# A change to a kernel

A Trainium2 kernel in raw Bass. Each change is traced through the code before it is run; then its result is given, and at the end why.

## The inputs

From the reference program:

~~~python
D_MODEL = 1024
BATCH = 1
SEQ = 2048
DEPTH = 1
DEC_BATCH = 8
DEC_SEQ = 8
PAST_LEN = 512
PAGE_SIZE = 128
D_ATTN = D_MODEL // 2
D_HGRN = D_MODEL - D_ATTN
D_MIX = D_ATTN + D_HGRN
A_HEADS = 4
A_DV = D_ATTN // A_HEADS
A_DQK = A_DV // 2
ROT_DIM = A_DQK // 4
ROPE_THETA = 500000.0
H_HEADS = 4
H_DK = D_HGRN // H_HEADS
H_DV = D_HGRN // H_HEADS
HGRN_CHUNK = 64
Q_BLOCK = 128
EPS = 1e-6
kernel_name = "hymba_diffattn_hgrn2_step"
_drawn_inputs = setup_inputs
def setup_inputs(seed: int = 0) -> dict:
    key = jax.random.key(seed)
    ks = jax.random.split(key, 20)
    n_pages = PAST_LEN // PAGE_SIZE
    n_used = DEC_BATCH * n_pages
    n_pool = n_used + max(1, n_used // 4)
    f32 = jnp.float32
    d_in = 2 * A_HEADS * 2 * A_DQK + A_HEADS * A_DV + D_ATTN + 2 * H_HEADS * H_DK + H_HEADS * H_DV + D_HGRN
    page_table = jax.random.permutation(ks[5], n_pool)[:n_used].reshape(DEC_BATCH, n_pages).astype(jnp.int32)
    return {
        "x_prompt": jax.random.normal(ks[0], (BATCH, SEQ, D_MODEL), f32),
        "x_sample": jax.random.normal(ks[1], (DEC_BATCH, DEC_SEQ, D_MODEL), f32),
        "cache_k": jax.random.normal(ks[2], (DEPTH, n_pool, PAGE_SIZE, A_HEADS, 2 * A_DQK), f32),
        "cache_v": jax.random.normal(ks[3], (DEPTH, n_pool, PAGE_SIZE, A_HEADS, A_DV), f32),
        "state_hgrn": 0.5 * jax.random.normal(ks[4], (DEPTH, DEC_BATCH, H_HEADS, H_DK, H_DV), f32),
        "page_table": page_table,
        "norm_g": 1.0 + 0.02 * jax.random.normal(ks[6], (DEPTH, D_MODEL), f32),
        "w_in": jax.random.normal(ks[7], (DEPTH, D_MODEL, d_in), f32) * D_MODEL ** -0.5,
        "q_norm_g": 1.0 + 0.02 * jax.random.normal(ks[8], (DEPTH, A_DQK), f32),
        "k_norm_g": 1.0 + 0.02 * jax.random.normal(ks[9], (DEPTH, A_DQK), f32),
        "lambda_q1": 0.1 * jax.random.normal(ks[10], (DEPTH, A_DQK), f32),
        "lambda_k1": 0.1 * jax.random.normal(ks[11], (DEPTH, A_DQK), f32),
        "lambda_q2": 0.1 * jax.random.normal(ks[12], (DEPTH, A_DQK), f32),
        "lambda_k2": 0.1 * jax.random.normal(ks[13], (DEPTH, A_DQK), f32),
        "subln_g": 1.0 + 0.02 * jax.random.normal(ks[14], (DEPTH, A_DV), f32),
        "hgrn_lb_logits": 0.1 * jax.random.normal(ks[15], (DEPTH + 1, H_HEADS * H_DK), f32),
        "hgrn_norm_g": 1.0 + 0.02 * jax.random.normal(ks[16], (DEPTH, H_DV), f32),
        "w_out": jax.random.normal(ks[17], (DEPTH, D_MIX, D_MODEL), f32) * D_MIX ** -0.5,
    }
def setup_inputs(seed=0):
    import zlib
    import numpy as np
    out = dict(_drawn_inputs(seed))
    spreads = {}
    factors = {'q_norm_g': 8.0,
     'lambda_q1': 200.0,
     'lambda_q2': 59.648,
     'subln_g': 138.518,
     'hgrn_norm_g': 103.83,
     'lambda_k2': 8.0}
    for name, (base, spread) in spreads.items():
        noise = np.random.default_rng([zlib.crc32(name.encode()), seed]).standard_normal(out[name].shape)
        drawn = base * np.exp(spread * noise) if base else spread * noise
        out[name] = __import__('jax').numpy.asarray(drawn.astype(out[name].dtype))
    for name, factor in factors.items():
        out[name] = (out[name] * factor).astype(out[name].dtype)
    return out
~~~

## The kernel

This version passes the check below. Parts that the changes do not touch are left out, as marked.

~~~python
from contextlib import ExitStack
import numpy as np
import concourse.bass as bass
from concourse import mybir
ALU = mybir.AluOpType
ACT = mybir.ActivationFunctionType
AX = mybir.AxisListType
F32 = mybir.dt.float32
F32R = mybir.dt.float32r
BF16 = mybir.dt.bfloat16
I32 = mybir.dt.int32
P = 128
# ... lines 13 to 16 left out
NP = SEQ // P
NT = NP + 1
GW = 512
NG = 8
H = 4
DQ = 64
DV = 128
# ... lines 24 to 51 left out
def after(eng, sem, count):
    if not isinstance(count, int) or count > 0:
        eng.wait_ge(sem, count)
# ... lines 55 to 81 left out
def level_views(ap, width):
    v = ap.rearrange("p (n two w) -> p n two w", two=2, w=width // 2)
    n = v.shape[1]
    ref = v[:, :, 0, width // 2 - 1:width // 2].broadcast_to([P, n, width // 2])
    return v[:, :, 0, :], v[:, :, 1, :], ref
def decay_differences(dve, b, lv, blocks, last, n0=0):
# ... lines 88 to 93 left out
    first = pair[:, :, 0:1].broadcast_to([P, pair.shape[1], 2])
# ... lines 95 to 98 left out
    end = run[:, :, last - 1:last].broadcast_to([P, run.shape[1], last])
# ... lines 100 to 108 left out
def leaf_products(dve, lv, q, k):
    n = q.shape[1]
    dve.tensor_tensor(lv[:, LEAF_Q:LEAF_QE + 1, :], lv[:, LEAF_Q:LEAF_QE + 1, :], q[:, None, :].broadcast_to([P, 2, n]), ALU.mult)
    return dve.tensor_tensor(lv[:, LEAF_K:LEAF_KD + 1, :], lv[:, LEAF_K:LEAF_KD + 1, :], k[:, None, :].broadcast_to([P, 2, n]), ALU.mult)
# ... lines 113 to 121 left out
def pass_projections(nc, io, keep, first):
    with ExitStack() as ctx:
        def sb(name, shape, dt=F32):
            return ctx.enter_context(nc.sbuf_tensor("h_" + name, shape, dt))
        def sem(name):
            return ctx.enter_context(nc.semaphore("h_" + name))
# ... lines 128 to 158 left out
        state = sb("state", [P, H, DV])
# ... lines 160 to 169 left out
        ng = sb("ng", [P, DV])
# ... lines 171 to 176 left out
        s = {n: sem(n) for n in (
# ... lines 178 to 183 left out
            "o_rs", "o_norm", "o_g", "o_out")}
        s["w_staged"] = [sem(f"w_staged{b}") for b in range(PIECES)]
        s["proj"] = [sem(f"proj{g}") for g in range(8)]
        for n in ("xs_load", "x2_store", "x2_load", "store_q"):
            s[n] = [sem(f"{n}{p}") for p in range(2)]
# ... lines 189 to 197 left out
        def _(sp):
# ... lines 199 to 243 left out
            def broadcast(name):
                return io[name].partition_broadcast(P).rearrange("p a b -> p (a b)")
# ... lines 246 to 270 left out
            sp.dma_start(ng[:, :], broadcast("hgrn_norm_g")).then_inc(s["consts"], 16)
# ... lines 272 to 313 left out
            def store(t):
                sp.wait_ge(s["o_out"], t + 1)
                sp.dma_start(io["mr_s"][t * P:(t + 1) * P, :], o_out).then_inc(s["store"], 16)
            for t in range(2, NT):
                again(t)
                if t >= 3:
                    store(t - 3)
            store(NP - 2)
# ... lines 322 to 333 left out
            store(NP - 1)
# ... lines 335 to 341 left out
        def _(pool):
            def scale_x(t):
                pool.wait_ge(s["xs_load"][t % 2], 16 * (t // 2 + 1))
                pool.tensor_tensor(xs[t % 2], xs[t % 2], wg[:, :, None].broadcast_to([P, KD, P]), ALU.mult).then_inc(s["x_scaled"], 1)
            def rotate(t):
                n, q = place[t], qk[:, t % 2]
                pool.wait_ge(s["qk_norm"], 2 * n + 2)
                pool.tensor_tensor(q.rearrange("p (a h) d -> p a h d", a=2), q.rearrange("p (a h) d -> p a h d", a=2),
                                   qkg[:, :, None, :].broadcast_to([P, 2, 8, DQ]), ALU.mult).then_inc(s["qk_g"], 1)
                pool.wait_ge(s["qk_g"], n + 1)
                tile = rope[:, t:t + 1, :]
                cc = tile[:, :, 0:2 * HALF].broadcast_to([P, 16, 2 * HALF])
                lo = tile[:, :, 2 * HALF:3 * HALF].broadcast_to([P, 16, HALF])
                hi = tile[:, :, 3 * HALF:4 * HALF].broadcast_to([P, 16, HALF])
# ... lines 356 to 382 left out
            def gated_at_the_end(t, pt):
                g3 = gate[:, pt].rearrange("p (h v) -> p h v", h=H)
                pool.wait_ge(s["gate"], t + 1)
                pool.tensor_tensor(g3, g3, ng[:, None, :].broadcast_to([P, H, DV]), ALU.mult).then_inc(s["o_g"], 1)
                pool.wait_ge(s["o_g"], t + 1)
                pool.wait_ge(s["o_norm"], t + 1)
                pool.tensor_tensor(o_out, o_out, gate[:, pt], ALU.mult).then_inc(s["o_out"], 1)
            def gated(t, pt):
                pool.wait_ge(s["o_norm"], t + 1)
                o3 = o_out.rearrange("p (h v) -> p h v", h=H)
                pool.tensor_tensor(o3, o3, ng[:, None, :].broadcast_to([P, H, DV]), ALU.mult).then_inc(s["o_g"], 1)
                pool.wait_ge(s["o_g"], t + 1)
# ... lines 395 to 402 left out
        def _(act):
# ... lines 404 to 560 left out
            def o_stats(t):
                act.wait_ge(s["av"], 4 * t + 4)
                after(act, s["store"], 16 * t)
                act.activation(o_out, ops.rearrange("p h v -> p (h v)"), ACT.Square).then_inc(s["o_sq"], 1)
                act.wait_ge(s["o_ss"], t + 1)
                act.activation(oss[:, 1], oss[:, 0], ACT.Sqrt, bias=eps[:, 0:1], scale=1.0 / DV).then_inc(s["o_root"], 1)
# ... lines 567 to 603 left out
        def _(dve):
# ... lines 605 to 632 left out
            def norm_qk(t):
# ... lines 634 to 640 left out
                for g in range(2):
                    dve.tensor_tensor(qk[:, p, 8 * g:8 * g + 8], bank[g + 4 * p].rearrange("p (a b) -> p a b", b=DQ),
                                      ss[:, 2, 8 * g:8 * g + 8, None].broadcast_to([P, 8, DQ]), ALU.mult).then_inc(s["qk_norm"], 1)
            def forget_and_map_constants():
# ... lines 645 to 647 left out
                dve.tensor_tensor(lbt[:, 3:5], lbt[:, 0:2], lbt[:, 2, None, :].broadcast_to([P, 2, H]), ALU.subtract).then_inc(s["lb"], 1)
# ... lines 649 to 657 left out
                dve.tensor_tensor(lbt[:, 3:5], lbt[:, 3:5], lbt[:, 5, None, :].broadcast_to([P, 2, H]), ALU.mult).then_inc(s["lb"], 1)
# ... lines 659 to 747 left out
            def o_norm(t):
                o3 = o_out.rearrange("p (h v) -> p h v", h=H)
                dve.wait_ge(s["o_sq"], t + 1)
                dve.tensor_reduce(oss[:, 0], o3, AX.X, ALU.add).then_inc(s["o_ss"], 1)
# ... lines 752 to 754 left out
                dve.tensor_tensor(o3, ops, oss[:, 2, :, None].broadcast_to([P, H, DV]), ALU.mult).then_inc(s["o_norm"], 1)
# ... lines 756 to 797 left out
        def _(pe):
# ... lines 799 to 880 left out
            def out_rows(t, pt, h):
# ... lines 882 to 886 left out
                pe.matmul(ops[:, h, :], att[:, h % 2], v_tok[:, pt, h * DV:(h + 1) * DV], start=True, stop=False)
# ... lines 888 to 895 left out
            def gains(t, pt):
                pe.wait_ge(s["kd_tok"], t + 1)
                pe.wait_ge(s["qT"], t + 2)
                for h in range(H):
                    mm = pe.matmul(tps[:, h, :], kd_tok[:, h * P:(h + 1) * P], v_tok[:, pt, h * DV:(h + 1) * DV],
# ... lines 901 to 940 left out
TILES = list(range(1, NP, 2)) + list(range(NP - 2, -1, -2))
def pass_attention(nc, io, keep, first, ahead):
    with ExitStack() as ctx:
        def sb(name, shape, dt=F32):
            return ctx.enter_context(nc.sbuf_tensor("p_" + name, shape, dt))
        def sem(name):
            return ctx.enter_context(nc.semaphore("p_" + name))
# ... lines 948 to 950 left out
        buf, landed = ahead
        K_hi, K_lo = (sb(n, [P, H, SEQ], F32R) for n in ("K_hi", "K_lo"))
        V = sb("V", [P, NP, H * DV])
        raw_rows, left = first
        qk_in = [raw_rows[:, r * GW:(r + 1) * GW] for r in range(3)] + [sb("qk_in", [P, GW])[:, :]]
        Q_hi = [sb(f"Q_hi{p}", [P, H, P], F32R) for p in range(2)]
        Q_lo = [sb(f"Q_lo{p}", [P, H, P], F32R) for p in range(2)]
        sc = [sb(f"scores{m}", [P, 4 - m, SEQ]) for m in range(2)]
        WT = sb("WT", [P, 2, 4, P])
        added = sb("added", [P, 5 * P])
        mx = sb("mx", [P, 2, 2, 4])
        nmx = sb("nmx", [P, 2, 2])
        ls = sb("ls", [P, 2, 2, H])
        rl = sb("rl", [P, H])
        coef = sb("coef", [P, H])
        r0 = sb("r0", [P, H])
        ob = sb("ob", [P, 2, H * DV])
        sps = [ps(f"sps{n}", [P, 512]) for n in range(4)]
        tps = [ps(f"tps{n}", [P, 4, P]) for n in range(2)]
        ops = [ps(f"ops{n}", [P, H, DV]) for n in range(2)]
        s = {n: sem(n) for n in ("v_load0", "v_load1", "v_load2", "v_load3", "mask_load", "zero", "hi",
# ... lines 972 to 978 stand in the diff
        place = {i: u for u, i in enumerate(TILES)}
        chunks = [[(c, min(512, (i + 1) * P - c)) for c in range(0, (i + 1) * P, 512)] for i in TILES]
        raw, tile_raw = [], {}
        for u, i in enumerate(TILES):
            new = [("k", t) for t in range(max((-1, *TILES[:u])) + 1, i + 1)] + [("q", i)]
            tile_raw[u] = range(len(raw), len(raw) + len(new))
            raw += new
        def prepared(n):
            u, h = divmod(n, H)
            return tile_raw[u + 1][h - 1:h] if h and u + 1 < NP else ()
        raw_use, first_sc, first_wt, n_use, n_wt = {}, {}, {}, 0, 0
        for r in tile_raw[0]:
            raw_use[r] = n_use
            n_use += 1
        for n in range(n_heads):
            u, h = divmod(n, H)
            for r in prepared(n):
                raw_use[r] = n_use
# ... lines 997 to 999 left out
            n_wt += len(chunks[u])
        first_wt[n_heads] = n_wt
        def n_chunks(n):
            return len(chunks[n // H]) if 0 <= n < n_heads else 0
        def width(n):
            return (TILES[n // H] + 1) * P
        def split_out(r):
            kind, t = raw[r]
            if kind == "k":
                return K_hi[:, :, t * P:(t + 1) * P], K_lo[:, :, t * P:(t + 1) * P]
            p = place[t] % 2
            return Q_hi[p][:, :, :], Q_lo[p][:, :, :]
        @block.sync
        def _(sp):
            def load(r):
                if r >= 4:
                    sp.wait_ge(s["sps_full"], raw_use[r - 4] + 1)
                kind, t = raw[r]
# ... lines 1018 to 1024 stand in the diff
            sp.wait_ge(s["left_tiles"], 16 * NP)
            sp.wait_ge(s["left_tail"], 96)
            sp.dma_start(added[:, 4 * P:5 * P], io["causal"]).then_inc(s["mask_load"], 16)
            load(3)
            load_v(0)
            def output_loads():
                for i in range(2):
                    sp.dma_start(buf["mr"][:, i], io["mr_s"][i * P:(i + 1) * P, :]).then_inc(landed["mr_load"][i], 16)
                    sp.dma_start(buf["ga"][:, i], io["ga_s"][i * P:(i + 1) * P, :]).then_inc(landed["ga_load"][i], 16)
                for n in range(4):
                    ks, cols = w_piece(n)
                    sp.dma_start(w_stage_of(buf["S"])[:, n], io["w_out"].rearrange("(k p) n -> p k n", p=P)[:, ks, cols])\
                      .then_inc(landed["w_load"][n], 16)
            at = 4
            for u in range(NP):
                if u == NP - 4:
                    output_loads()
                if 1 <= u < 4:
                    load_v(u)
                while at < len(raw) and at - 4 <= tile_raw[u][-1]:
                    load(at)
                    at += 1
# ... lines 1047 to 1054 stand in the diff
            pool.wait_ge(s["left_tail"], 96)
            pool.memset(added[:, 0:4 * P], 0.0).then_inc(s["zero"], 1)
        @block.scalar
        def _(act):
            def split_hi(r):
                k = raw_use[r]
                act.wait_ge(s["sps_full"], k + 1)
                kind, t = raw[r]
                if kind == "q" and place[t] >= 2:
                    act.wait_ge(s["sps_full"], first_sc[H * (place[t] - 1)])
                act.activation(split_out(r)[0], sps[k % 4][:, :].rearrange("p (h t) -> p h t", h=H), ACT.Copy).then_inc(s["hi"], 1)
            def exp_row(n, m):
                u, h = divmod(n, H)
                act.wait_ge(s["neg_max"], n + 1)
                row = sc[m][:, n % (4 - m), 0:width(n)]
                act.activation(row, row, ACT.Exp, bias=nmx[:, n % 2, m:m + 1],
                               accum_out=ls[:, u % 2, m, h:h + 1]).then_inc(s["exp"], 1)
            def weights_out(n, c):
# ... lines 1073 to 1095 left out
        def _(dve):
# ... lines 1097 to 1114 left out
                                                 ALU.add, ALU.max, mx[:, n % 2, m, c:c + 1]).then_inc(s["sps_read"], 1)
                dve.wait_ge(s["sps_read"], first_sc[n] + 2 * len(chunks[u]))
                if n >= 2:
                    dve.wait_ge(s["exp"], 2 * n - 2)
                dve.tensor_reduce(nmx[:, n % 2, :], mx[:, n % 2, :, 0:last + 1], AX.X, ALU.max, negate=True).then_inc(s["neg_max"], 1)
            def combine(n):
                u, h = divmod(n, H)
                dve.wait_ge(s["exp"], 2 * n + 2)
                dve.reciprocal(rl[:, h:h + 1], ls[:, u % 2, 1, h:h + 1]).then_inc(s["recip"], 1)
                dve.wait_ge(s["recip"], n + 1)
                dve.tensor_scalar(coef[:, h:h + 1], rl[:, h:h + 1], ls[:, u % 2, 0, h:h + 1], nlam[:, 0:1],
                                  ALU.mult, ALU.mult).then_inc(s["coef"], 1)
                w = width(n)
                dve.wait_ge(s["coef"], n + 1)
                dve.scalar_tensor_tensor(out=sc[0][:, n % 4, 0:w], in0=sc[1][:, n % 3, 0:w], scalar=coef[:, h:h + 1],
                                         in1=sc[0][:, n % 4, 0:w], op0=ALU.mult, op1=ALU.add).then_inc(s["weights"], 1)
            def out_rows(u):
                dve.reciprocal(r0[:, :], ls[:, u % 2, 0, :]).then_inc(s["r0"], 1)
# ... lines 1133 to 1139 stand in the diff
            for r in tile_raw[0]:
                split_lo(r)
            dve.wait_ge(s["mask_load"], 16)
            for n in range(n_heads + 4):
                if 2 <= n < n_heads + 2:
                    combine(n - 2)
                if n < n_heads:
                    for r in prepared(n):
                        split_lo(r)
                    rows(n)
                if n >= 4 and n % H == H - 1:
                    out_rows((n - 4) // H)
        @block.tensor
        def _(pe):
            def prep(r):
                k = raw_use[r]
                if r < 3:
                    pe.wait_ge(s["raw"], 48)
# ... lines 1158 to 1188 left out
            def values(n, c):
# ... lines 1190 to 1196 left out
                for b in range(w // P):
                    kb = c0 // P + b
                    mm = pe.matmul(ops[u % 2][:, h, :], WT[:, g % 2, b, :], V[:, kb, h * DV:(h + 1) * DV],
                                   start=(kb == 0), stop=(kb == TILES[u]))
# ... lines 1201 to 1227 left out
def pass_samples_output(nc, io, keep, ahead):
    with ExitStack() as ctx:
        def sb(name, shape, dt=F32):
            return ctx.enter_context(nc.sbuf_tensor("f_" + name, shape, dt))
        def sem(name):
            return ctx.enter_context(nc.semaphore("f_" + name))
# ... lines 1234 to 1257 left out
        part = sb("part", [P, 2, DV])
# ... lines 1259 to 1265 left out
        buf, landed = ahead
# ... lines 1267 to 1270 left out
        v_own = sb("v_own", [P, DEC_B, DV])
# ... lines 1272 to 1278 left out
        r_ng = sb("r_ng", [P, DV])
        o_in, ga, mr = sb("o_in", [P, 2, GW]), buf["ga"], buf["mr"]
# ... lines 1281 to 1283 left out
        ng = sb("ng", [P, 2, DV])
# ... lines 1285 to 1297 left out
        rps = ps("rps", [P, H, DV])
        ups = ps("ups", [P, 4, DV])
        s = {n: sem(n) for n in ("pages", "new", "consts", "zero", "sign", "new_ps", "Q", "K_new", "kc", "vc", "kT_ps", "kT", "scores",
                                 "row_max", "neg_max", "exp", "recip", "coef", "pT_ps", "pT", "outs", "part", "part_store", "w_hi", "w_lo",
                                 "lf_load", "qk_load", "load", "state_load", "eps", "cumsum", "diff", "decay", "ebc", "level_operands",
                                 "leaf_q", "leaf_k", "levels", "masked", "att", "kdT_ps", "kd_tok", "q_own", "v_own", "av", "gain_ps",
                                 "scaled", "state", "r_sq", "r_ss", "r_root", "r_rs", "r_norm", "r_g", "r_out", "r_store", "state_store",
                                 "ng", "ng_scaled", "o_sq", "o_ss", "o_root", "o_rs", "o_norm", "o_g", "gated", "mT_ps", "mT_hi",
                                 "mT_lo", "y_ps", "y", "maps", "sum", "sum_store")}
        s.update(landed)
        for n in ("o_load", "x_load", "store"):
            s[n] = [sem(f"{n}{p}") for p in range(2)]
        block = open_block(nc, ctx, s.values())
        @block.sync
        def _(sp):
            def load(dst, src, done):
                sp.dma_start(dst, src).then_inc(s[done], 16)
            def load_y(i, half=None):
                p, rows = i % 2, P if i < NP else NS
                r = slice(i * P, i * P + rows)
                if i >= 2:
                    sp.wait_ge(s["mT_ps"], 2 * i - 2)
                if i == NP:
                    sp.wait_ge(s["sum_store"], 16)
                    sp.wait_ge(s["r_store"], 16)
                if half != 1:
                    sp.dma_start(o_in[0:rows, p], io["o_s"][r, :]).then_inc(s["o_load"][p], 16)
                if half != 0:
                    sp.dma_start(mr[0:rows, p], io["mr_s"][r, :]).then_inc(s["mr_load"][p], 16)
                    if i >= 2:
                        sp.wait_ge(s["gated"], i - 1)
                    sp.dma_start(ga[0:rows, p], io["ga_s"][r, :]).then_inc(s["ga_load"][p], 16)
            def load_x(i):
                p, rows = i % 2, P if i < NP else NS
                if i >= 2:
                    sp.wait_ge(s["store"][p], 16 * (i // 2))
                sp.dma_start(xt[0:rows, p], io["x"][i * P:i * P + rows, :]).then_inc(s["x_load"][p], 16)
            def store_y(i):
                sp.wait_ge(s["y"], 2 * i + 2)
                if i < NP:
                    sp.dma_start(io["y_p"][i * P:(i + 1) * P, :], xt[:, i % 2]).then_inc(s["store"][i % 2], 16)
                else:
                    sp.dma_start(io["y_s"], xt[0:NS, i % 2]).then_inc(s["store"][i % 2], 16)
            def load_w(n):
                ks, cols = w_piece(n)
                if n >= 4:
                    sp.wait_ge(s["w_lo"], n - 3)
                sp.dma_start(w_stage[:, n % 4], io["w_out"].rearrange("(k p) n -> p k n", p=P)[:, ks, cols]).then_inc(s["w_load"][n % 4], 16)
            def page_rows(j, g):
                page = sp.value_load(pages[0:1, j * NPG + g:j * NPG + g + 1], min_val=0, max_val=N_POOL - 1)
                return bass.ds(page * PAGE, PAGE)
            def keys(j):
                if j >= 1:
                    sp.wait_ge(s["kT_ps"], 4 * j)
                for g in range(NPG):
                    sp.dma_start(kc[:, g], io["cache_k"][page_rows(j, g), :]).then_inc(s["kc"], 16)
            def vals(j):
                if j >= 1:
                    sp.wait_ge(s["outs"], j)
                for g in range(NPG):
                    sp.dma_start(vc[:, g], io["cache_v"][page_rows(j, g), :]).then_inc(s["vc"], 16)
                sp.dma_start(v_new[:, :], io["v_s"][j * DEC_T:(j + 1) * DEC_T, :]).then_inc(s["vc"], 16)
            def store_part(j):
                sp.wait_ge(s["part"], j + 1)
                sp.dma_start(io["part_s"][j], part[:, j % 2]).then_inc(s["part_store"], 16)
# ... lines 1363 to 1375 stand in the diff
            keys(0)
# ... lines 1377 to 1383 stand in the diff
            load(qT[:, :], io["hq_s"], "qk_load")
            load(kT[:, :], io["hk_s"], "qk_load")
            load(v_tok[:, :], io["hv_s"], "load")
            load(runs[:, :], io["runs"], "load")
            load(level[:, :, :], io["level_mask"][:, n0:n0 + 3], "load")
            load(gate[:, :], io["hg_s"], "load")
            load(r_ng[:, :], io["hgrn_norm_g"].partition_broadcast(P).rearrange("p a b -> p (a b)"), "load")
            load_y(3)
            for n in range(QUARTERS - 8):
                i, q = divmod(n, 8)
                j, r, h = sample_step(n)
                if q == 1 and i >= 1:
                    store_y(i - 1)
                if q == 4:
                    if i >= 1:
                        load_x(i + 1)
                    if 1 <= i and i + 3 < NP:
                        load_y(i + 3)
                if n in STATE_AT:
# ... lines 1403 to 1405 left out
                    load(S[:, :, a], io["state"][:, a].rearrange("b d v -> d b v"), "state_load")
# ... lines 1407 to 1415 left out
                        sp.wait_ge(s["part_store"], 16 * DEC_B)
                        for b in range(DEC_B):
                            for m in range(2):
                                src = io["part_s"][b].rearrange("(h x) v -> x h v", h=H)[m * DEC_T:(m + 1) * DEC_T]
                                sp.dma_start(maps[b * DEC_T:(b + 1) * DEC_T, m], src).then_inc(s["maps"], 16)
                if n == 8 * (NP - 3) - 1:
                    sp.wait_ge(s["r_out"], 1)
                    sp.dma_start(io["mr_s"][NP * P:NP * P + NS, :], o_rows[0:NS, :]).then_inc(s["r_store"], 16)
                    sp.wait_ge(s["sum"], 1)
                    sp.dma_start(io["o_s"][NP * P:NP * P + NS, :], maps[:, 0].rearrange("p h v -> p (h v)")).then_inc(s["sum_store"], 16)
                if n == 8 * (NP - 2) - 1:
                    load_y(NP)
            store_y(NP - 1)
            store_y(NP)
            sp.wait_ge(s["store"][0], 16 * (NP // 2 + 1))
            sp.wait_ge(s["store"][1], 16 * (NP // 2))
            sp.wait_ge(s["state_store"], 16 * H)
        @block.gpsimd
# ... lines 1434 to 1444 stand in the diff
                pool.wait_ge(s["decay"], 1)
                for slot, width in levels:
                    e_lo, e_up, _ = level_views(lv[:, slot - n0, :], width)
                    _, q_up, _ = level_views(qT[:, :], width)
                    k_lo, _, _ = level_views(kT[:, :], width)
                    pool.tensor_tensor(e_up, e_up, q_up, ALU.mult)
                    last = pool.tensor_tensor(e_lo, e_lo, k_lo, ALU.mult)
                last.then_inc(s["level_operands"], 1)
            def own_values(h):
                if h == 0:
                    pool.wait_ge(s["load"], 80)
                    pool.wait_ge(s["new_ps"], 2)
                else:
                    pool.wait_ge(s["gain_ps"], 2 * h)
                pool.tensor_tensor(v_own[:, :, :], v_tok[:, None, h * DV:(h + 1) * DV].broadcast_to([P, DEC_B, DV]),
                                   runs[:, :, None].broadcast_to([P, DEC_B, DV]), ALU.mult).then_inc(s["v_own"], 1)
            def state_gates():
                r3 = o_rows[:, :].rearrange("p (h v) -> p h v", h=H)
                pool.wait_ge(s["r_norm"], 1)
                pool.tensor_tensor(r3, r3, r_ng[:, None, :].broadcast_to([P, H, DV]), ALU.mult).then_inc(s["r_g"], 1)
                pool.wait_ge(s["r_g"], 1)
                pool.tensor_tensor(o_rows[:, :], o_rows[:, :], gate[:, :], ALU.mult).then_inc(s["r_out"], 1)
            pool.memset(Q[:, :, :, :], 0.0).then_inc(s["zero"], 1)
# ... lines 1468 to 1475 stand in the diff
                if q == 5 and i + 2 <= NP:
                    gates(i + 2)
                if n == 21:
                    level_operands()
                if r == 0 and 0 <= h < H:
                    own_values(h)
                if h == H and r == 8:
                    state_gates()
        @block.scalar
        def _(act):
            def squares(i):
                act.wait_ge(s["o_load"][i % 2], 16 * (i // 2 + 1))
                after(act, s["o_ss"], i)
                act.activation(sq[:, :], o_in[:, i % 2], ACT.Square).then_inc(s["o_sq"], 1)
                act.wait_ge(s["o_ss"], i + 1)
                after(act, s["o_rs"], i)
                act.activation(oss[:, 1], oss[:, 0], ACT.Sqrt, bias=eps[:, 0:1], scale=1.0 / DV).then_inc(s["o_root"], 1)
            def hi_part(i, b):
                act.wait_ge(s["mT_ps"], 2 * i + 2 - b)
                act.activation(mT_hi[i % 2][:, 4 * b:4 * b + 4, :], ytp[:, :, :], ACT.Copy).then_inc(s["mT_hi"], 1)
            def w_rounded(n):
                ks, cols = w_piece(n)
                act.wait_ge(s["w_load"][n % 4], 16 * (n // 4 + 1))
# ... lines 1499 to 1514 left out
                act.wait_ge(s["kdT_ps"], 1)
                act.activation(kd_tok[:, :], ups[:, :, :].rearrange("p h d -> p (h d)"), ACT.Copy).then_inc(s["kd_tok"], 1)
            def state_stats():
                act.wait_ge(s["av"], H)
                act.activation(o_rows[:, :], rps[:, :, :].rearrange("p h v -> p (h v)"), ACT.Square).then_inc(s["r_sq"], 1)
                act.wait_ge(s["r_ss"], 1)
                act.activation(r_oss[:, 1], r_oss[:, 0], ACT.Sqrt, bias=eps[:, 0:1], scale=1.0 / DV).then_inc(s["r_root"], 1)
            w_rounded(0)
            hi_part(0, 1)
            w_rounded(1)
            act.wait_ge(s["eps"], 1)
            squares(0)
            w_rounded(2)
            w_rounded(3)
            for n in range(QUARTERS - 8):
                i, q = divmod(n, 8)
                j, r, h = sample_step(n)
                if n < 4:
                    w_rounded(4 + n)
                if n == 0:
                    hi_part(0, 0)
                if n == 1:
                    squares(1)
                if q == (1 if i else 5):
                    hi_part(i + 1, 1)
                if q == (3 if i else 7):
# ... lines 1541 to 1547 stand in the diff
                if r == 4:
                    exp_row(j)
                if h == -1 and r == 10:
                    key_rows()
                if h == H and r == 5:
# ... lines 1553 to 1566 stand in the diff
                                  ALU.subtract).then_inc(s["mT_lo"], 1)
            def add_x(i, g):
                p = i % 2
                dve.wait_ge(s["x_load"][p], 16 * (i // 2 + 1))
                dve.wait_ge(s["y_ps"], 2 * i + g + 1)
                dve.tensor_tensor(xt[:, p, g * GW:(g + 1) * GW], yps[g][:, :], xt[:, p, g * GW:(g + 1) * GW], ALU.add).then_inc(s["y"], 1)
            def w_rest(n):
                ks, cols = w_piece(n)
                dve.wait_ge(s["w_hi"], n + 1)
                dve.tensor_tensor(w_lo[:, ks, cols], w_stage[:, n % 4], f32(w_hi[:, ks, cols]), ALU.subtract).then_inc(s["w_lo"], 1)
            def new_columns():
                dve.wait_ge(s["zero"], 2)
                dve.wait_ge(s["new_ps"], 1)
                for m in range(2):
                    rows = slice(m * DQ, (m + 1) * DQ)
                    for h in range(H):
                        last = dve.tensor_copy(Q[rows, :, h, m * DEC_T:(m + 1) * DEC_T],
                                               pps[rows, h, 0:NS].rearrange("p (b t) -> p b t", b=DEC_B))
# ... lines 1585 to 1629 left out
            def leaves():
                dve.wait_ge(s["qk_load"], 32)
                dve.wait_ge(s["decay"], 1)
                dve.tensor_tensor(lv[:, LEAF_Q - n0:LEAF_QE + 1 - n0, :], lv[:, LEAF_Q - n0:LEAF_QE + 1 - n0, :],
                                  qT[:, None, :].broadcast_to([P, 2, GW]), ALU.mult).then_inc(s["leaf_q"], 1)
                dve.tensor_tensor(lv[:, LEAF_K - n0:LEAF_KD + 1 - n0, :], lv[:, LEAF_K - n0:LEAF_KD + 1 - n0, :],
                                  kT[:, None, :].broadcast_to([P, 2, GW]), ALU.mult).then_inc(s["leaf_k"], 1)
                dve.wait_ge(s["leaf_q"], 1)
            def level_rows(h):
                dve.wait_ge(s["load"], 80)
# ... lines 1640 to 1645 left out
                dve.wait_ge(s["zero"], 3)
                after(dve, s["av"], h)
                dve.tensor_copy(q_diag, lv[:, LEAF_QE - n0, h * P:h * P + NS].rearrange("p (b t) -> p b t", b=DEC_B)).then_inc(s["q_own"], 1)
            def decayed_state(h):
                dve.wait_ge(s["ebc"], 1)
                dve.wait_ge(s["av"], h + 1)
                dve.tensor_tensor(S[:, :, h], S[:, :, h], ebc[:, h, :, None].broadcast_to([P, DEC_B, DV]), ALU.mult).then_inc(s["scaled"], 1)
            def add_gains(h, b):
                dve.wait_ge(s["scaled"], h + 1)
                dve.wait_ge(s["gain_ps"], 2 * h + b + 1)
                dve.tensor_tensor(S[:, 4 * b:4 * b + 4, h], S[:, 4 * b:4 * b + 4, h], ups[:, :, :], ALU.add).then_inc(s["state"], 1)
            def state_norm():
                dve.wait_ge(s["r_sq"], 1)
                dve.tensor_reduce(r_oss[:, 0], o_rows[:, :].rearrange("p (h v) -> p h v", h=H), AX.X, ALU.add).then_inc(s["r_ss"], 1)
                dve.wait_ge(s["r_root"], 1)
                dve.reciprocal(r_oss[:, 2], r_oss[:, 1]).then_inc(s["r_rs"], 1)
                dve.wait_ge(s["r_rs"], 1)
                dve.tensor_tensor(o_rows[:, :].rearrange("p (h v) -> p h v", h=H), rps[:, :, :],
# ... lines 1664 to 1675 stand in the diff
                j, r, h = sample_step(n)
                if n < 4:
# ... lines 1678 to 1684 stand in the diff
                if q == (1 if i else 5) and i < NP:
# ... lines 1686 to 1692 stand in the diff
                    map_signs()
                if n == 16:
                    decay_sums()
                if n == 18:
                    differences()
                if n == 23:
                    leaves()
                if r == 4:
                    row(j)
                if r == 7:
                    weights_out(j)
                if r == 9:
                    out_part(j)
                if 0 <= h < H:
                    if r == 1:
                        level_rows(h)
                        own_queries(h)
                    if r == 5:
# ... lines 1711 to 1721 left out
        def _(pe):
            def columns(i, b):
                p = i % 2
                if b == 1:
                    after(pe, s["mT_lo"], 2 * i)
                    pe.wait_ge(s["mr_load"][p], 16 * (i // 2 + 1))
# ... lines 1728 to 1730 left out
                src = (o_in, mr)[b]
# ... lines 1732 to 1786 left out
            def values(j):
                pe.wait_ge(s["pT"], 2 * j + 2)
                pe.wait_ge(s["vc"], 16 * (NPG + 1) * (j + 1))
                for g in range(NPG):
                    for h in range(H):
                        pe.matmul(ops[32 * h:32 * h + 32, :], PT[:, g, 32 * h:32 * h + 32], vc[:, g, h * DV:(h + 1) * DV],
                                  start=(g == 0), stop=False)
                for h in range(H):
                    mm = pe.matmul(ops[32 * h:32 * h + 32, :], PT[0:DEC_T, NPG, 32 * h:32 * h + 32], v_new[:, h * DV:(h + 1) * DV],
# ... lines 1796 to 1810 left out
                pe.matmul(ups[:, 2, :], lv[:, LEAF_K - n0, c], lv[:, LEAF_Q - n0, c], start=True, stop=True).then_inc(s["levels"], 1)
            def state_rows(h):
                pe.wait_ge(s["att"], h + 1)
                pe.wait_ge(s["q_own"], h + 1)
                pe.wait_ge(s["load"], 80)
                pe.wait_ge(s["state_load"], 16 * H)
                pe.matmul(rps[:, h, :], att[:, h, :], v_tok[:, h * DV:(h + 1) * DV], start=True, stop=False)
                for b in range(DEC_B):
                    mm = pe.matmul(rps[:, h, :], q_rows[:, b, :], S[:, b, h, :], start=False, stop=(b == DEC_B - 1))
                mm.then_inc(s["av"], 1)
            def gains(h, b):
                pe.wait_ge(s["v_own"], h + 1)
                pe.wait_ge(s["masked"], h + 1)
                after(pe, s["state"], 2 * h + b)
                pe.matmul(ups[:, :, :].rearrange("p b v -> p (b v)"), kd_tok[:, h * P:(h + 1) * P],
                          v_own[:, 4 * b:4 * b + 4, :].rearrange("p b v -> p (b v)"), start=True, stop=True).then_inc(s["gain_ps"], 1)
            columns(0, 1)
            for n in range(QUARTERS):
# ... lines 1829 to 1835 stand in the diff
                if q == (3 if i else 7) and i < NP:
                    columns(i + 1, 0)
                if 0 <= r < NPG:
                    key_columns(j, r)
                if r == 4:
                    scores(j)
                if r == 7:
                    weight_columns(j)
                if r == 9:
                    values(j)
                if n == START - 2:
                    new_columns()
                if h == -1 and r == 10:
                    decayed_keys()
                if 0 <= h < H:
                    if r == 1:
                        level_products(h)
                    if r == 5:
                        state_rows(h)
                    if r == 8:
                        gains(h, 0)
                    if r == 10:
                        gains(h, 1)
def build_program(nc, io):
    with ExitStack() as ctx:
        ident = ctx.enter_context(nc.sbuf_tensor("ident", [P, P], F32))
        rstd = ctx.enter_context(nc.sbuf_tensor("rstd", [P, 32], F32))
        nlam = ctx.enter_context(nc.sbuf_tensor("nlam", [P, 16], F32))
        keep = (ident, rstd, nlam)
        first = (ctx.enter_context(nc.sbuf_tensor("raw_rows", [P, 3 * GW], F32)),
                 {n: ctx.enter_context(nc.semaphore("left_" + n)) for n in ("raw", "store", "tail")})
        pass_projections(nc, io, keep, first)
# ... lines 1868 to 1874 stand in the diff
    inv = (np.float32(500000.0) ** (-np.arange(0, 2 * HALF, 2, dtype=np.float32) / np.float32(2 * HALF))).astype(np.float32)
    pos = np.concatenate([np.arange(SEQ), PAST + np.tile(np.arange(DEC_T), DEC_B), np.zeros(P - NS)]).astype(np.float32)
    ang = (pos[:, None] * inv[None, :]).astype(np.float32)
    c, n = np.cos(ang), np.sin(ang)
    table = np.concatenate([c, c, -n, n], axis=1).astype(np.float32)
    return np.ascontiguousarray(table.reshape(NT, P, 4 * HALF).transpose(1, 0, 2))
def shape_constants():
    t = np.arange(P)
    level = np.zeros((P, NL, P), np.float32)
    for n, w in enumerate(BLOCKS):
        same = (t[:, None] // w) == (t[None] // w)
        level[:, n] = same & (t[:, None] % w < w // 2) & (t[None] % w >= w // 2)
    level[:, NL - 1] = (t[:, None] // 2 == t[None] // 2) & (t[:, None] <= t[None])
    near = np.stack([level[b:b + BLK, FAR:, b:b + BLK] for b in range(0, P, BLK)]).reshape(P, NEAR, BLK)
    in_block = (t[:, None] // BLK == np.arange(P // BLK)[None]).astype(np.float32)
    causal = np.where(t[None] > t[:, None], NEG, 0.0).astype(np.float32)
    new_mask = np.where(np.arange(DEC_T)[None] > (t % DEC_T)[:, None], NEG, 0.0).astype(np.float32)
    is_map = np.stack([(t % 32) // DEC_T == 0, (t % 32) // DEC_T == 1], 1).astype(np.float32)
# ... lines 1893 to 1897 left out
_OUTS = {"y_p": (SEQ, D), "y_s": (NS, D), "k_p": (SEQ, GW), "v_p": (SEQ, GW), "s_p": (H, P, DV),
         "k_s": (NS, GW), "v_s": (NS, GW), "s_s": (DEC_B, H, P, DV)}
_SCRATCH = {"q_s": (NT * P, GW), "ga_s": (NT * P, GW), "o_s": (NT * P, GW), "mr_s": (NT * P, GW), "part_s": (DEC_B, P, DV),
            "hq_s": (P, GW), "hk_s": (P, GW), "hl_s": (P, GW), "hv_s": (P, GW), "hg_s": (P, GW),
            "xh_s": (NT, P, D), "xl_s": (NT, P, D)}
def kernel(**inputs):
# ... lines 1904 to 1906 left out
    arrays = {
# ... lines 1908 to 1912 left out
        "state": a["state_hgrn"].reshape(DEC_B, H, P, DV),
# ... lines 1914 to 1919 left out
    for name in ("q_norm_g", "k_norm_g", "lambda_q1", "lambda_k1", "lambda_q2", "lambda_k2", "subln_g", "hgrn_norm_g"):
# ... lines 1921 to 1923 left out
    io, fed = {}, {}
# ... lines 1925 to 1927 left out
        io[name] = nc.dram_tensor(f"in_{name}", v.shape, mybir.dt.from_np(v.dtype), kind="ExternalInput").ap()
    for name, shape in _OUTS.items():
        io[name] = nc.dram_tensor(f"out_{name}", shape, F32, kind="ExternalOutput").ap()
    for name, shape in _SCRATCH.items():
        io[name] = nc.dram_tensor(f"tmp_{name}", shape, F32, kind="Internal").ap()
# ... lines 1933 to 1935 left out
    return (o["y_p"].reshape(1, SEQ, D), o["y_s"].reshape(DEC_B, DEC_T, D),
            o["k_p"].reshape(1, 1, SEQ, H, P), o["v_p"].reshape(1, 1, SEQ, H, DV), o["s_p"].reshape(1, 1, H, P, DV),
            o["k_s"].reshape(1, DEC_B, DEC_T, H, P), o["v_s"].reshape(1, DEC_B, DEC_T, H, DV),
            o["s_s"].reshape(1, DEC_B, H, P, DV))
~~~

## The check

Each version is built for the chip and then run in the instruction-level simulator with its race detector on. The run must end, and the outputs must be finite and agree with the reference within bounds. A version can fail by a data race, a semaphore race, a deadlock, NaN or inf, wrong values, a read of memory that it has not written, or a refusal by the build. The simulator fills memory that was never written with NaN and refuses most reads of bytes that still belong to an earlier tile.

## Change 1, to the kernel above

~~~diff
--- before.py
+++ after.py
@@ -972,7 +972,6 @@
                                  "sps_full", "sps_read", "neg_max", "exp", "recip", "coef",
                                  "weights", "wT_ps", "wT", "out_ps", "r0", "out")}
         s["qk_load"] = [sem(f"qk_load{p}") for p in range(4)]
-        s["store"] = [sem(f"store{p}") for p in range(2)]
         s["raw"], s["left_tiles"], s["left_tail"] = left["raw"], left["store"], left["tail"]
         block = open_block(nc, ctx, s.values())
         n_heads = NP * H
@@ -1018,7 +1017,7 @@
                 sp.dma_start(qk_in[r % 4], io["k_p" if kind == "k" else "q_s"][t * P:(t + 1) * P, :]).then_inc(s["qk_load"][r % 4], 16)
             def store(u):
                 sp.wait_ge(s["out"], u + 1)
-                sp.dma_start(io["o_s"][TILES[u] * P:(TILES[u] + 1) * P, :], ob[:, u % 2]).then_inc(s["store"][u % 2], 16)
+                sp.dma_start(io["o_s"][TILES[u] * P:(TILES[u] + 1) * P, :], ob[:, u % 2]).then_inc(landed["o_store"][u % 2], 16)
             def load_v(q):
                 sp.dma_start(V[:, 4 * q:4 * q + 4, :], io["v_p"].rearrange("(b p) n -> p b n", p=P)[:, 4 * q:4 * q + 4, :])\
                   .then_inc(s[f"v_load{q}"], 16)
@@ -1047,8 +1046,6 @@
                 if u >= 1:
                     store(u - 1)
             store(NP - 1)
-            for p in range(2):
-                sp.wait_ge(s["store"][p], 16 * NP // 2)
         @block.gpsimd
         def _(pool):
             pool.wait_ge(s["left_tiles"], 16 * NP)
@@ -1133,7 +1130,7 @@
                 dve.wait_ge(s["r0"], u + 1)
                 dve.wait_ge(s["out_ps"], first_wt[H * (u + 1)])
                 if u >= 2:
-                    dve.wait_ge(s["store"][u % 2], 16 * (u // 2))
+                    dve.wait_ge(landed["o_store"][u % 2], 16 * (u // 2))
                 dve.tensor_tensor(ob[:, u % 2].rearrange("p (h v) -> p h v", h=H), ops[u % 2][:, :, :],
                                   r0[:, :, None].broadcast_to([P, H, DV]), ALU.mult).then_inc(s["out"], 1)
             dve.wait_ge(s["zero"], 1)
@@ -1363,13 +1360,17 @@
             def store_state(h):
                 sp.wait_ge(s["state"], 2 * h + 2)
                 sp.dma_start(io["s_s"][:, h].rearrange("b d v -> d b v"), S[:, :, h]).then_inc(s["state_store"], 16)
+            load(ng[:, 0], io["subln_g"].partition_broadcast(P).rearrange("p a b -> p (a b)"), "ng")
+            for p in range(2):
+                sp.wait_ge(s["o_store"][p], 16 * NP // 2)
             load_y(0, 0)
-            load(ng[:, 0], io["subln_g"].partition_broadcast(P).rearrange("p a b -> p (a b)"), "ng")
+            load_y(1, 0)
             load(pages[:, :], io["page_table"], "pages")
-            load_y(1, 0)
+            load_w(4)
             load_x(0)
-            for n in range(4, 8):
+            for n in range(5, 8):
                 load_w(n)
+            load_y(2)
             load(qk_new[:, 0], io["q_s"][NP * P:NP * P + NS, :], "new")
             load(qk_new[:, 1], io["k_s"], "new")
             sp.wait_ge(s["pages"], 16)
@@ -1377,7 +1378,6 @@
             load(mask[:, :], io["new_mask"], "consts")
             load(is_map[:, :], io["is_map"], "consts")
             load_x(1)
-            load_y(2)
             vals(0)
             load(lfT[:, :], io["hl_s"], "lf_load")
             load(go[:, :], io["run_go"], "lf_load")
@@ -1434,11 +1434,11 @@
         def _(pool):
             def gates(i):
                 p = i % 2
-                o3 = o_in[:, p].rearrange("p (h v) -> p h v", h=H)
+                g3 = ga[:, p].rearrange("p (h v) -> p h v", h=H)
+                pool.wait_ge(s["ga_load"][p], 16 * (i // 2 + 1))
+                pool.tensor_tensor(g3, g3, ng[:, 1, None, :].broadcast_to([P, H, DV]), ALU.mult).then_inc(s["o_g"], 1)
+                pool.wait_ge(s["o_g"], i + 1)
                 pool.wait_ge(s["o_norm"], i + 1)
-                pool.tensor_tensor(o3, o3, ng[:, 1, None, :].broadcast_to([P, H, DV]), ALU.mult).then_inc(s["o_g"], 1)
-                pool.wait_ge(s["o_g"], i + 1)
-                pool.wait_ge(s["ga_load"][p], 16 * (i // 2 + 1))
                 pool.tensor_tensor(o_in[:, p], o_in[:, p], ga[:, p], ALU.mult).then_inc(s["gated"], 1)
             def level_operands():
                 pool.wait_ge(s["qk_load"], 32)
@@ -1468,8 +1468,8 @@
             pool.memset(zero[:, :], 0.0).then_inc(s["zero"], 1)
             pool.wait_ge(s["ng_scaled"], 1)
             gates(0)
+            gates(1)
             pool.memset(q_own[:, :], 0.0).then_inc(s["zero"], 1)
-            gates(1)
             for n in range(QUARTERS - 8):
                 i, q = divmod(n, 8)
                 j, r, h = sample_step(n)
@@ -1541,7 +1541,7 @@
                     hi_part(i + 1, 0)
                 if 0 <= r < NPG:
                     keys_out(j, r)
-                if q == 5 and i + 2 <= NP:
+                if q == (5 if i else 7) and i + 2 <= NP:
                     squares(i + 2)
                 if n == 18:
                     decays()
@@ -1553,14 +1553,18 @@
                     state_stats()
         @block.vector
         def _(dve):
-            def norm(i):
-                o3 = o_in[:, i % 2].rearrange("p (h v) -> p h v", h=H)
+            def norm_sums(i):
                 dve.wait_ge(s["o_sq"], i + 1)
                 dve.tensor_reduce(oss[:, 0], sq[:, :].rearrange("p (h v) -> p h v", h=H), AX.X, ALU.add).then_inc(s["o_ss"], 1)
+            def norm_rows(i):
+                o3 = o_in[:, i % 2].rearrange("p (h v) -> p h v", h=H)
                 dve.wait_ge(s["o_root"], i + 1)
                 dve.reciprocal(oss[:, 2], oss[:, 1]).then_inc(s["o_rs"], 1)
                 dve.wait_ge(s["o_rs"], i + 1)
                 dve.tensor_tensor(o3, o3, oss[:, 2, :, None].broadcast_to([P, H, DV]), ALU.mult).then_inc(s["o_norm"], 1)
+            def norm(i):
+                norm_sums(i)
+                norm_rows(i)
             def lo_part(i, b):
                 dve.wait_ge(s["mT_hi"], 2 * i + 2 - b)
                 dve.tensor_tensor(mT_lo[i % 2][:, 4 * b:4 * b + 4, :], ytp[:, :, :], f32(mT_hi[i % 2][:, 4 * b:4 * b + 4, :]),
@@ -1664,12 +1668,15 @@
                                   r_oss[:, 2, :, None].broadcast_to([P, H, DV]), ALU.mult).then_inc(s["r_norm"], 1)
             dve.memset(eps[:, :], EPS).then_inc(s["eps"], 1)
             w_rest(0)
+            for p in range(2):
+                dve.wait_ge(s["o_store"][p], 16 * NP // 2)
             lo_part(0, 1)
-            w_rest(1)
             dve.wait_ge(s["ng"], 16)
             dve.tensor_scalar(ng[:, 1], ng[:, 0], 1.0 - LAM_INIT, None, ALU.mult).then_inc(s["ng_scaled"], 1)
-            norm(0)
+            w_rest(1)
+            norm_sums(0)
             w_rest(2)
+            norm_rows(0)
             w_rest(3)
             for n in range(QUARTERS):
                 i, q = divmod(n, 8)
@@ -1678,7 +1685,7 @@
                     w_rest(4 + n)
                 if n == 0:
                     lo_part(0, 0)
-                if n == 1:
+                if n == 2:
                     norm(1)
                 if q == (3 if i else 5) or q == 7:
                     add_x(i, q // 7)
@@ -1686,7 +1693,7 @@
                     lo_part(i + 1, 1)
                 if q == (3 if i else 7) and i < NP:
                     lo_part(i + 1, 0)
-                if q == 5 and i + 2 <= NP:
+                if q == (5 if i else 7) and i + 2 <= NP:
                     norm(i + 2)
                 if n == START - 2:
                     new_columns()
@@ -1829,7 +1836,7 @@
                 i, q = divmod(n, 8)
                 j, r, h = sample_step(n)
                 quarter(i, q)
-                if n == 3:
+                if n == 2:
                     columns(0, 0)
                 if q == (1 if i else 5) and i < NP:
                     columns(i + 1, 1)
@@ -1868,7 +1875,7 @@
         ahead = ({n: ctx.enter_context(nc.sbuf_tensor("ahead_" + n, shape, F32))
                   for n, shape in (("mr", [P, 2, GW]), ("ga", [P, 2, GW]), ("S", [P, DEC_B, H, DV]))},
                  {n: [ctx.enter_context(nc.semaphore(f"ahead_{n}{p}")) for p in range(m)]
-                  for n, m in (("mr_load", 2), ("ga_load", 2), ("w_load", 4))})
+                  for n, m in (("mr_load", 2), ("ga_load", 2), ("w_load", 4), ("o_store", 2))})
         pass_attention(nc, io, keep, first, ahead)
         pass_samples_output(nc, io, keep, ahead)
 def rotary_table():
~~~

### Trace

1. Hunks in order.
 - Attention pass: local `s["store"]` is dropped.
 - Attention `store(u)` now increments `landed["o_store"][u % 2]`.
 - The two closing waits on the SP queue are dropped.
 - `out_rows` in the attention pass waits on `landed["o_store"]`.
 - Last pass, SP: `ng` is loaded first, then come `o_store` waits, `load_y(0,0)`, `load_y(1,0)`, pages, `load_w(4)`, `load_x(0)`, `load_w(5..7)`, and `load_y(2)` moved up.
 - Pool `gates`: the norm gain multiplies `ga` instead of `o_in`.
 - Pool prologue: `gates(1)` goes ahead of the `q_own` memset.
 - ACT: `squares(2)` moves from n=5 to n=7.
 - DVE: `norm` is split into `norm_sums` and `norm_rows`.
 - DVE prologue: `o_store` waits are added, `ng` scaling goes ahead of `w_rest(1)`, and the halves of norm 0 go around `w_rest(2)`.
 - DVE loop: `norm(1)` moves from n=1 to n=2, and `norm(2)` from n=5 to n=7.
 - PE: `columns(0, 0)` moves from n=3 to n=2.
 - `build_program`: `o_store` is added as two semaphores.

2. `o_store` counts. NP = 2048/128 = 16, so u = 0..15 gives eight stores per parity, 8·16 = 128. The waits ask `16 * NP // 2` = 128. Inside the attention pass, u=2 waits 16 on parity 0 and u=15 waits 112 on parity 1, each with one store of that parity outstanding. The name reaches the last pass through `s.update(landed)`, beside `mr_load`, which also carries counts over the pass boundary. The counts agree.

3. Does `load_y(0, 0)` read `o_s` before it is written? The last store is TILES[15] = 0, rows 0..127. SP waits both parities to 128 before the first `o_s` load. The Trainium skill states that only the full DMA increment shows the data has landed, and 128 is the full count of all eight, so this read is ordered.

4. Removed end waits and `ob`. The stores may still read `ob` while the last pass starts. ACT (`w_rounded(0)`, `hi_part(0, 1)`), Pool (`memset(Q)`), DVE (`eps`, `w_rest(0)`) and the `ng` load write without an `o_store` wait. Whether any of them lies over `ob` depends on allocations that are mostly left out. This stays open and is not counted as a finding.

5. `gates`. For i=0: wait `ga_load[0]` 16, scale `ga`, wait `o_g` 1, wait `o_norm` 1, multiply, `gated` 1. A reload of `ga` for i=2 waits `gated >= 1`, after both accesses of tile 0. The in-place scaling is ordered by `o_g`, and the product is the same up to rounding. For i=16 only 64 rows are reloaded; the others stay written from tile 14 and finite.

6. DVE and ACT prologues. ACT runs `w_rounded(0)`, `hi_part(0,1)`, `w_rounded(1)`, wait `eps`, `squares(0)`, `w_rounded(2)`, `w_rounded(3)`. DVE runs `w_rest(0)`, `lo_part(0,1)`, `ng`, `w_rest(1)` (w_hi 2), `norm_sums(0)` (o_sq 1, gives o_ss 1), `w_rest(2)` (w_hi 3), `norm_rows(0)`, `w_rest(3)`. `squares(0)` stops at `act.wait_ge(s["o_ss"], i + 1)`, that is 1. `norm_sums(0)` stands before `w_rest(2)`, so ACT is released before DVE needs w_hi 3. The prologue completes with w_hi = 4, w_lo = 4 and o_ss = 1.

7. This shows a coupling: ACT blocks inside `squares(i)` until DVE has made sums i. Does the move of `norm(1)` respect it? ACT in the loop: n=0 gives `w_rounded(4)` and `hi_part(0, 0)`. Then n=1 gives `w_rounded(5)` and, unchanged by the diff, `if n == 1: squares(1)`.

8. `squares(1)` by hand: wait `o_load[1]` 16 (from `load_y(1,0)`), `after(act, s["o_ss"], 1)` passes, the Square makes o_sq = 2, then `act.wait_ge(s["o_ss"], 2)`. By this point ACT has rounded pieces 0..5. `w_rest(n)` takes piece n at `w_hi` n+1, so w_hi is 6. The body of `w_rounded` past its wait is left out, but the counts of `w_rest` fix one increment per piece. `w_rounded(6)` stands at n=2, behind this wait.

9. DVE in the loop: n=0 gives `w_rest(4)` (w_hi 5) and `lo_part(0, 0)`. n=1 gives `w_rest(5)` (w_hi 6); no norm follows now. n=2 begins with `if n < 4: w_rest(4 + n)`, which is `w_rest(6)`: `dve.wait_ge(s["w_hi"], 7)`. Only after it comes `if n == 2: norm(1)`, whose `norm_sums(1)` would raise o_ss to 2.

10. Can anything else release either side? `o_ss` is incremented only in `norm_sums`, and its next call on DVE is the one behind `w_rest(6)`. `w_hi` reaches 7 only by `w_rounded(6)`, which on ACT lies behind the o_ss wait. The Trainium skill describes the ACT and DVE queues as strict FIFO, so neither instruction is overtaken. The cycle is ACT waits o_ss 2, DVE waits w_hi 7. In the earlier placement `norm(1)` followed `w_rest(5)` at n=1 and broke it.

11. Remaining places. SP: `load_w(7)` waits w_lo 4, met by the prologue, and `load_y(2)` waits mT_ps 2 from `columns(0, 0)` at n=2 of PE, which needs `gated` 1 and pieces already split. START is not printed, so its relation to n=2 is not checked. Moving `squares(2)` and `norm(2)` together to n=7 keeps them paired: ACT's next w piece is past by then, and the pool's `gates(2)` at n=5 only waits longer.

12. Weighing. The cycle of step 10 needs no timing luck and is met on every schedule shortly after the last pass begins. The possible `ob` overlap of step 4 comes earlier in time, but it depends on unseen addresses. The forecast is a hang, with ACT in `squares(1)` and DVE in `w_rest(6)`.

Verdict before the run: it deadlocks (chance of passing: 3 in 100).

### Result

The version deadlocked.

~~~text
DeadlockException: Deadlock detected!
simulate(): machine quiescent with 37 timeline(s) still parked — deadlock:
  core 0 I-16034: parked on SemWait { wait: SyncWait { sync_type: semaphore, id: 156, ant_name: Some("f_mT_ps"), wait_mode: sem_ge_imm, wait_value: Some(4), wait_reg: None }, receive_overhead_ns: 0 }
  core 0 I-17153: parked on SemWait { wait: SyncWait { sync_type: semaphore, id: 159, ant_name: Some("f_o_norm"), wait_mode: sem_ge_imm, wait_value: Some(2), wait_reg: None }, receive_overhead_ns: 35 }
  core 0 I-17276: parked on SemWait { wait: SyncWait { sync_type: semaphore, id: 162, ant_name: Some("f_o_ss"), wait_mode: sem_ge_imm, wait_value: Some(2), wait_reg: None }, receive_overhead_ns: 4 }
  core 0 I-17569: parked on SemWait { wait: SyncWait { sync_type: semaphore, id: 246, ant_name: Some("f_w_hi"), wait_mode: sem_ge_imm, wait_value: Some(7), wait_reg: None }, receive_overhead_ns: 7 }
[cut]
~~~

## Trying a fix

Step 10 found it: `f_o_ss` 2 is ACT's wait in `squares(1)`, `f_w_hi` 7 is DVE's in `w_rest(6)`; `f_o_norm` 2 (`gates(1)`) and `f_mT_ps` 4 (`load_y(3)`) follow. The list is cut. `w_rounded(6)` must precede `squares(1)`; moving `squares(1)` keeps `norm(1)`'s new place.

~~~diff
--- before.py
+++ after.py
@@ -1534,5 +1534,5 @@
                 if n == 0:
                     hi_part(0, 0)
-                if n == 1:
+                if n == 2:
                     squares(1)
                 if q == (1 if i else 5):
~~~

At n=2 ACT now runs `w_rounded(6)` first, so `w_hi` reaches 7, DVE passes `w_rest(6)` and `norm_sums(1)` answers `squares(1)`. No count or space changes. The tile 2 pair already matches at n=7. The wait for `mT_ps` 4 shows that `load_y(2)` passed. The risks are a race hidden later in the pass and `ob` under an unseen allocation; the run reached the stall without reporting one. Chance of passing: 86 in 100.

The patched version passed the check.

The pass confirms that the cycle is gone in the simulator, with `columns(0, 0)` still at n=2; the patched version was not run on a chip. The patch cures the fault and adds no wait. It gives up only `squares(1)` ahead of `w_rounded(6)`. "`w_rounded(6)` must precede `squares(1)`" holds only while `norm(1)` stands behind `w_rest(6)` on DVE: restoring `norm(1)` to n=1, or putting it ahead of `w_rest(6)` within n=2, would also break this cycle; neither was run.

## Why change 1 failed

The deciding rule is in-order issue: the code gives the order, and the Trainium skill's TensorE page calls the ScalarE and VectorE queues strict FIFO. Before the change `norm(1)` came between `w_rest(5)` and `w_rest(6)`, so DVE answered ACT before asking for the next piece. A chip would hang too; that is not run.

The trace in hindsight. The forecast was right, and steps 8 to 10 decided it.

Step 4 rested on left-out allocations: early writes in the last pass may lie over `ob` while its stores still read it. The patched version keeps the same early writes and the same `o_store` waits, so its pass shows no race there that the checker reports; the addresses remain unprinted.

Step 11 left START unchecked and took the body of `columns` on trust. The pass of the patched version settles the remaining moves taken together, `squares(2)` and `norm(2)` at n=7 among them, for the simulator only.

To carry over. When one half of a handshake between two in-order queues is moved, list what each queue now runs before its half. Check that no wait there needs an increment lying behind the other queue's wait, as `w_rest(6)` did here.
